# A change to a kernel

A Trainium2 kernel in Tile. Each change is traced through the code before it is run; then its result is given, and at the end why.

## The inputs

From the reference program:

~~~python
D_MODEL = 2048
BATCH = 1
SEQ = 128
DEPTH = 1
DEC_BATCH = 1
DEC_SEQ = 256
PAST_LEN = 128
GRID_W = 64
D_MIX = D_MODEL
D_HY = D_MIX // 2
HY_ORDER = 2
HY_SHORT = 3
HY_BANDS = 16
HY_EMB_DIM = 1 + 2 * HY_BANDS
HY_FILTER_HIDDEN = 64
HY_SIN_FREQ = 1.0
HY_WINDOW_SHIFT = 0.05
HY_DECAY_MIN = 3.07
HY_DECAY_MAX = 15.35
D_GDN = D_MIX - D_HY
GDN_HEADS = 8
GDN_DK = D_GDN // GDN_HEADS
GDN_DV = D_GDN // GDN_HEADS
GDN_SHORT = 3
GDN_CHUNK = 64
W_IN_COLS = 3 * D_HY + 4 * D_GDN + 4 * GDN_HEADS
D_FF = 5632
N_MOD = 9
RMS_EPS = 1e-6
POS_BASE = 10000.0
kernel_name = 'hyena_gdn_macaron_prefix_flow_step'
~~~

The reference program's inputs, by name, type and shape:

~~~text
x_prompt: float32 [1, 128, 2048]
x_sample: float32 [1, 256, 2048]
state_gdn: float32 [1, 1, 2, 8, 128, 128]
c: float32 [1, 2048]
c_ctx: float32 [2048]
ada_w: float32 [1, 2048, 18432]
ada_b: float32 [1, 18432]
norm_pre: float32 [1, 3, 2048]
norm_post: float32 [1, 3, 2048]
ffn_wg: float32 [1, 2, 2048, 5632]
ffn_wu: float32 [1, 2, 2048, 5632]
ffn_wd: float32 [1, 2, 5632, 2048]
w_in: float32 [1, 2048, 7200]
w_out: float32 [1, 2048, 2048]
hy_conv_w: float32 [1, 3, 3072]
hy_f_w1: float32 [1, 33, 64]
hy_f_b1: float32 [1, 64]
hy_f_w2: float32 [1, 64, 64]
hy_f_b2: float32 [1, 64]
hy_f_w3: float32 [1, 64, 4096]
hy_decay: float32 [1, 2, 1024]
hy_bias: float32 [1, 2, 1024]
hy_out_norm: float32 [1, 1024]
gdn_conv_w: float32 [1, 3, 3072]
gdn_a_log: float32 [1, 2, 8]
gdn_dt_bias: float32 [1, 2, 8]
gdn_o_norm: float32 [1, 128]
~~~

## The kernel

This version passes the check below. Parts that the changes do not touch are left out, as marked.

~~~python
import itertools
import math
from contextlib import ExitStack
import ml_dtypes
import numpy as np
import concourse.bass as bass
import concourse.tile as tile
from concourse import mybir
F32 = mybir.dt.float32
F32R = mybir.dt.float32r
BF16 = mybir.dt.bfloat16
AF = mybir.ActivationFunctionType
ALU = mybir.AluOpType
PSUM = bass.MemoryType.PSUM
DRAM = bass.MemoryType.DRAM
P = 128
D = 2048
KT = D // P
NP_ = 128
NS = 256
T = NP_ + NS
FF = 5632
NBLK = FF // 512
NMOD = 9
DH = 1024
HEADS = 8
EPS = 1e-6
GRID_W = 64
BANDS = 16
HID = 64
LEVELS = (2, 4, 8, 16, 32, 64)
SEG = ((0, NP_), (NP_, T))
_IN = ["x_prompt", "x_sample", "state_gdn", "c", "c_ctx", "ada_w", "ada_b", "norm_pre", "norm_post",
# ... lines 34 to 36 left out
_OUT = [(1, NP_, D), (1, NS, D), (1, 1, 2, HEADS, 128, 128)]
def constants():
    f4 = np.float32
    c = {}
    quarter = D // 4
    rows = NS // GRID_W
    r = np.repeat(np.arange(rows, dtype=f4), GRID_W)
    col = np.tile(np.arange(GRID_W, dtype=f4), rows)
    om = (f4(1.0) / np.power(f4(10000.0), np.arange(quarter, dtype=f4) / f4(quarter))).astype(f4)
    ar = (r[:, None] * om[None]).astype(np.float64)
    ac = (col[:, None] * om[None]).astype(np.float64)
    fr = np.concatenate([np.sin(ar), np.cos(ar)], axis=-1)[::GRID_W]
    fc = np.concatenate([np.sin(ac), np.cos(ac)], axis=-1)[:GRID_W]
    c["postok"] = np.concatenate([np.repeat(fr, GRID_W, axis=0), np.tile(fc, (rows, 1))], axis=1).astype(f4)
    by_feature = lambda a: a.T.reshape(8, P, -1).transpose(1, 0, 2).reshape(P, -1)
    c["pos"] = np.concatenate([by_feature(fr), by_feature(fc)], axis=1).astype(f4)
    i = np.arange(P)
    ident = np.eye(P)
    ones = np.ones((P, P))
    c["base"] = np.concatenate([ident, ones], axis=1).astype(f4)
    tri_f = (i[:, None] <= i[None, :]) * 1.0
    tri_b = (i[:, None] >= i[None, :]) * 1.0
    strict_f = (i[:, None] > i[None, :]) * 1.0
    strict_b = (i[:, None] < i[None, :]) * 1.0
    lv = np.zeros((P, len(LEVELS), P))
    for a, n in enumerate(LEVELS):
        blk, half = i // (2 * n), (i // n) % 2
        lv[:, a, :] = (blk[:, None] == blk[None, :]) & (half[:, None] != half[None, :])
    one = np.zeros((P, 2, P))
    one[:, 0, :] = -1.0 * ((i[:, None] % 2 == 0) & (i[None, :] == i[:, None] + 1))
    one[:, 1, :] = -1.0 * ((i[:, None] % 2 == 1) & (i[None, :] == i[:, None] - 1))
    c["tri"] = np.concatenate([tri_f, tri_b, strict_f, strict_b], axis=1).astype(f4)
    c["lv"] = np.concatenate([one.reshape(P, -1), lv.reshape(P, -1)], axis=1).astype(ml_dtypes.bfloat16)
    def dft(n, t, f):
        ang = math.pi * ((t[:, None] * (2 * f[None, :] + 1)) % (4 * n)) / (2 * n)
        fwd = np.concatenate([np.cos(ang), -np.sin(ang)], axis=1)
        return fwd, np.concatenate([np.cos(ang).T, -np.sin(ang).T], axis=1) / n
    fwd, inv = zip(dft(NP_, i, i), dft(NS, 2 * i, i), dft(NS, 2 * i + 1, i))
    c["fwd"] = np.concatenate(fwd, axis=1).astype(f4)
    c["inv"] = np.concatenate(inv, axis=1).astype(f4)
    feats, tt = [], []
    for n, part in ((NP_, np.arange(NP_)), (NS, np.arange(0, NS, 2)), (NS, np.arange(1, NS, 2))):
        idx = part.astype(f4)
        t = idx / f4(n - 1)
        bands = np.arange(1, BANDS + 1, dtype=f4)
        ang = (f4(2.0 * math.pi / n) * idx[:, None] * bands[None, :]).astype(f4).astype(np.float64)
        feats.append(np.concatenate([t[:, None], np.cos(ang), np.sin(ang)], axis=-1).T)
        tt.append(t)
    c["feats"] = np.concatenate(feats, axis=1).astype(f4)
    c["tneg"] = -np.stack(tt, axis=1).astype(f4)
    return c
class Builder:
    def __init__(self, ctx, tc, ins, outs):
        self.ctx, self.tc, self.nc = ctx, tc, tc.nc
        self.I, self.O = ins, outs
        self.side, self.rate, self.credit, self.gate, self.gd, self.hold = None, 0.0, 0.0, [], {}, None
    def pool(self, stack, name, bufs=1, **kw):
        return stack.enter_context(self.tc.tile_pool(name=name, bufs=bufs, **kw))
    def aux(self, name="aux"):
        return self.psa.tile([P, 512], F32, tag="aux", name=name)
    def acc(self):
        return self.psm.tile([P, T], F32, tag="mm", name="mm")
    def split(self, hi, lo, src, eng=None):
        self.nc.scalar.copy(out=hi, in_=src)
        return (eng or self.nc.vector).tensor_tensor(out=lo, in0=src, in1=hi, op=ALU.subtract)
    def unit(self, src, cols=256, spare=None):
        nk = src.shape[0] // P
        self.credit += self.rate
        while self.credit >= 1.0 and self.side is not None:
            self.credit -= 1.0
            if next(self.side, self) is self:
                self.side = None
        raw = self.wp.tile([P, 4, 256], F32, tag="raw", name="raw", bufs=3)
        if spare is None:
            hi = self.wp.tile([P, 4, 256], F32R, tag="hi", name="hi", bufs=3)
            lo = self.wp.tile([P, 4, 256], F32R, tag="lo", name="lo", bufs=3)
        else:
            hi, lo = (spare.tile([P, 4, 256], F32R, tag="aw", name=n, bufs=2) for n in ("hi", "lo"))
        if cols > 256:
            raw, hi, lo = (a.rearrange("p k n -> p (k n)").rearrange("p (k n) -> p k n", n=cols) for a in (raw, hi, lo))
        with ExitStack() as st:
            for i in self.gate:
                st.enter_context(self.tc.issue_after(i))
            if self.hold is not None:
                if self.hold[0] <= 0:
                    st.enter_context(self.tc.issue_after(self.hold[1]))
                self.hold[0] -= 1
            self.nc.sync.dma_start(out=raw[:, :nk, :cols], in_=src.rearrange("(k p) n -> p k n", p=P))
            self.split(hi[:, :nk, :cols], lo[:, :nk, :cols], raw[:, :nk, :cols])
        return hi, lo
    def mm3(self, out, w, k, c, xh, xl, first, last):
        hi, lo = w
        t = self.nc.tensor
        t.matmul(out, hi[:, k, c], xh, start=first, stop=False)
        t.matmul(out, hi[:, k, c], xl, start=False, stop=False)
        t.matmul(out, lo[:, k, c], xh, start=False, stop=last)
    def proj(self, mats, xh, xl, order=(0, 1, 2, 3)):
        mats = [(m + (256,))[:3] for m in mats]
        res = [[self.acc() for _ in range(max(1, m[2] // P))] for m in mats]
        for a, kg in enumerate(order):
            us = [self.unit(w[kg * 512:kg * 512 + 512, c0:c0 + n], n) for w, c0, n in mats]
            for k in range(4):
                kk = kg * 4 + k
                for pts, u, m in zip(res, us, mats):
                    for n, pt in enumerate(pts):
                        wd = min(P, m[2])
                        self.mm3(pt[:wd], u, k, slice(n * P, n * P + wd), xh[:, kk], xl[:, kk],
                                 a == 0 and k == 0, a == len(order) - 1 and k == 3)
        return res
    def setup(self):
        nc, I = self.nc, self.I
        cst = self.cst
        base = cst.tile([P, 256], F32, name="base")
        nc.scalar.dma_start(out=base, in_=I["base"])
        self.ident, self.ones = base[:, 0:P], base[:, P:2 * P]
        small = cst.tile([P, 4], F32, name="small")
        nc.vector.memset(small[:, 0:1], 2.0 ** -16)
# ... lines 154 to 156 left out
        self.pick = cst.tile([P, 2, 32], F32, name="pick")
        nc.gpsimd.memset(self.pick, 0.0)
        for v in range(2):
            nc.gpsimd.memset(self.pick[:, v, v:v + 1], 1.0)
        mh = cst.tile([P, 16], F32, name="mh")
        nc.vector.memset(mh, -0.5)
        self.mhalf = mh
        rows = [("c", I["c"].rearrange("b (r p) -> (b r) p", p=P), KT),
                ("cc", I["c_ctx"].rearrange("(r p) -> r p", p=P), KT),
                ("adab", I["ada_b"].rearrange("l (r p) -> (l r) p", p=P), 144),
# ... lines 167 to 172 left out
                ("gconv", I["gdn_conv_w"].rearrange("l j (r p) -> (l j r) p", p=P), 72)]
        tot, n0 = sum(n for _, _, n in rows), 2 * KT
        starts = [0] + list(range(n0, tot, P)) + [tot]
        vec = cst.tile([P, tot], F32, name="vec")
        rt = self.early(len(starts) - 1, P)
        self.vec = {}
        loads = []
# ... lines 180 to 193 left out
        def vectors(g):
            a, b = starts[g], starts[g + 1]
            pt = self.aux()
            nc.tensor.transpose(pt[:, :b - a], rt[:b - a, g, :], self.ident[:b - a, :b - a])
            nc.vector.tensor_copy(out=vec[:, a:b], in_=pt[:, :b - a])
        vectors(0)
        cs = cst.tile([P, KT, 32], F32, name="cs")
# ... lines 201 to 204 left out
        self.modT = cst.tile([P, NMOD, 2, KT], F32, name="modT")
# ... lines 206 to 217 left out
    def load_x(self, x):
        nc, I = self.nc, self.I
        rows = NS // GRID_W
        xt = self.big.tile([P, 3, D], F32, tag="b24", name="xtok")
# ... lines 222 to 227 left out
        pr = po[:, :8 * rows].rearrange("p (k r) -> p k r", k=8)
# ... lines 229 to 246 left out
    def first_mods(self, pool, x, hh, hl, work):
        nc = self.nc
        w = self.I["ada_w"][0][:, :2 * D].rearrange("r (m c) -> r m c", m=2)
        ab = pool.tile([P, 2, KT], F32, name="ab0")
# ... lines 251 to 253 left out
        for g in range(2):
            pa = self.psm.tile([P, 512], F32, tag="mm", name="ada")
            for kt in range(KT):
                aw = pool.tile([P, 2, DH], F32, tag="aw", name="aw", bufs=3)
# ... lines 258 to 282 left out
    def ada(self, m, pool, after=None):
        nc = self.nc
        w = self.I["ada_w"]
        acc = pool.tile([P, 2, D], F32, tag="acc", name="acc", bufs=1)
        for kt in range(KT):
            for hf in range(2):
                aw = pool.tile([P, DH], F32, tag="aw", name="aw", bufs=2)
# ... lines 290 to 306 left out
        sb = pool.tile([P, DH], F32, tag="aw", name="asb", bufs=2)[:, :512]
        nc.scalar.copy(out=sb, in_=pa)
        pt = self.aux()
# ... lines 310 to 317 left out
    def tokens(self, pool):
        nc, I = self.nc, self.I
        self.xt = self.big.tile([P, 3, D], F32, tag="b24", name="xt")
# ... lines 321 to 324 left out
        for t in (1, 2):
            for hf in range(2):
                c = slice(hf * DH, hf * DH + DH)
                e = pool.tile([P, DH], F32, tag="aw", name="pos", bufs=2)
# ... lines 329 to 331 left out
    def gate_rows(self, i):
        nc = self.nc
        pg = self.gp.tile([P, 2, KT], F32, tag="pg", name="pg", bufs=1)
        for v in range(2):
            nc.vector.tensor_tensor(out=pg[:, v], in0=self.modT[:, 3 * i + 2, v], in1=self.vec["post"][:, i * KT:i * KT + KT],
                                    op=ALU.mult)
        pt = self.aux()
        nc.tensor.transpose(pt[:2 * KT, :P], pg.rearrange("p v k -> p (v k)"), self.ident)
        sb = self.gp.tile([2 * KT, P], F32, tag="pgr", name="pgr", bufs=1)
        nc.scalar.copy(out=sb, in_=pt[:2 * KT, :P])
        self.gd[i] = self.dram.tile([2, KT, P], F32, name=f"gate{i}")
        nc.gpsimd.dma_start(out=self.gd[i].rearrange("v k f -> (v k) f"), in_=sb)
    def gate_load(self, i, pool):
        grow = pool.tile([P, 2, D], F32, tag="acc", name="grow", bufs=1)
        self.nc.gpsimd.dma_start(out=grow, in_=self.gd[i].rearrange("v k f -> v (k f)").partition_broadcast(P))
        return grow
    def drain_side(self):
        while self.side is not None:
            if next(self.side, self) is self:
                self.side = None
    def rms(self, pool, get, n, const, ring):
# ... lines 353 to 359 left out
        sb = ring()
        nc.vector.tensor_copy(out=sb, in_=ps[:, :T])
        pt = self.aux("tok")
        for t in range(3):
            nc.tensor.matmul(pt[:, t:t + 1], sb[:, t * P:t * P + P], const, start=True, stop=True)
        r = pool.tile([P, 2, 3], F32, tag="r6", name="r6", bufs=1)
# ... lines 366 to 368 left out
    def coef(self, pool, i):
        ab = pool.tile([P, 2, KT], F32, tag="ab", name="ab", bufs=2)
        g = self.vec["pre"][:, i * KT:i * KT + KT]
        for v in range(2):
            self.nc.vector.scalar_tensor_tensor(out=ab[:, v], in0=self.modT[:, 3 * i + 1, v], scalar=1.0, in1=g,
                                                op0=ALU.add, op1=ALU.mult)
        return ab
    def modulate(self, pool, i, k, ab, x, rb, hh, hl, eng=None):
        nc = self.nc
        h = pool.tile([P, T], F32, tag="h", name="h", bufs=3)
        nc.vector.tensor_tensor(out=h, in0=x[:, k], in1=rb[:, :T], op=ALU.mult)
        for v, (a, b) in enumerate(SEG):
            nc.scalar.activation(out=h[:, a:b], in_=h[:, a:b], func=AF.Identity,
                                 bias=self.modT[:, 3 * i, v, k:k + 1], scale=ab[:, v, k:k + 1])
        return self.split(hh[:, k], hl[:, k], h, eng)
    def operands(self):
        return (self.big.tile([P, KT, T], F32R, tag="b24", name="hh"),
                self.big.tile([P, KT, T], F32R, tag="b24", name="hl"))
    def spread(self, r):
        rb = self.aux("rb")
        for t in range(3):
            self.nc.tensor.matmul(rb[:, t * P:t * P + P], r[:, t:t + 1].to_broadcast([P, P]), self.ident, start=True, stop=True)
        return rb
    def norm_start(self, i, x, y, grow, hh=None, hl=None):
        nc = self.nc
        ss = self.gp.tile([P, 3, 3, 5], F32, tag="ss", name="ss", bufs=1)
        nc.vector.memset(ss, 0.0)
        nc.vector.memset(ss[:, :, 0, 4:5], D * EPS)
        self.f = dict(i=i, x=x, y=y, grow=grow, hh=hh, hl=hl, ss=ss, r={}, late=[], early=2 if i == 1 else 1)
        if hh is not None:
            self.f["ab"] = self.coef(self.gp, i)
    def post(self, t, q, src):
# ... lines 401 to 403 left out
        junk = self.gp.tile([P, 512], F32, tag="junk", name="junk", bufs=1)
        nc.scalar.activation(out=junk, in_=src, func=AF.Square, accum_out=ss[:, 0, q:q + 1])
        nc.vector.tensor_tensor(out=y, in0=src, in1=f["grow"][:, min(t, 1), c], op=ALU.mult)
        if f["hh"] is not None:
            junk = self.gp.tile([P, 512], F32, tag="junk", name="junk", bufs=1)
            nc.scalar.activation(out=junk, in_=y, func=AF.Square, accum_out=ss[:, 2, q:q + 1])
            junk = self.gp.tile([P, 512], F32, tag="sx", name="junk", bufs=1)
            nc.vector.scalar_tensor_tensor(out=junk, in0=y, scalar=2.0, in1=f["x"][:, t, c], op0=ALU.mult, op1=ALU.mult,
                                           accum_out=ss[:, 1, q:q + 1])
    def factors(self, t):
        nc, f = self.nc, self.f
        st = nc.vector.scalar_tensor_tensor
        r = self.gp.tile([P, 5], F32, tag="r5", name="r5", bufs=3)
# ... lines 417 to 425 left out
    def chunk(self, q, t):
# ... lines 427 to 429 left out
        c, ts = slice(q * 512, q * 512 + 512), slice(t * P, t * P + P)
# ... lines 431 to 433 left out
        pt = self.aux()
        for k in range(4):
            nc.tensor.transpose(pt[:, k * P:k * P + P], y[:, k * P:k * P + P], self.ident)
        h = self.gp.tile([P, 4, P], F32, tag="h", name="h", bufs=3)
        first, last, late = (q, t) == (0, 2), (q, t) == (3, 2), q == 0 and t < 2
# ... lines 439 to 483 left out
    def by_token(self, steps, finish, spare=None):
        pts = [self.psm.tile([P, 512], F32, tag="mm", name="mt") for t in range(3)]
# ... lines 486 to 506 left out
    def ffn(self, l, x, hh, hl, ada, last=False):
        nc = self.nc
        wg, wu, wd = (self.I[n][0, l] for n in ("ffn_wg", "ffn_wu", "ffn_wd"))
        yacc = self.big.tile([P, 3, D], F32, tag="b24", name="yacc")
        def down(js, gs):
            end = js[-1] == NBLK - 1
            for db in range(4):
# ... lines 514 to 516 left out
                def finish(t, pt):
                    y = yacc[:, t, c]
                    if end:
                        new = self.gp.tile([P, 512], F32, tag="ysum", name="ysum", bufs=2)
                        nc.vector.tensor_tensor(out=new, in0=pt, in1=y, op=ALU.add)
                        self.post(t, db, new)
                        if db == 3:
                            self.done(t)
                    elif js[0] == 0:
                        nc.vector.tensor_copy(out=y, in_=pt)
                    else:
                        nc.vector.tensor_tensor(out=y, in0=pt, in1=y, op=ALU.add)
                self.by_token(steps, finish, ada if end and db == 3 else None)
        def up_gate(j):
            gh = self.gp.tile([P, 4, T], F32R, tag="gh", name="gh", bufs=2)
            gl = self.gp.tile([P, 4, T], F32R, tag="gl", name="gl", bufs=2)
            for pp in range(2):
# ... lines 534 to 540 left out
                for n in range(2):
                    i = pp * 2 + n
                    sg = self.sg.tile([P, T], F32, tag="sg", name="sg", bufs=2)
                    nc.scalar.activation(out=sg, in_=pg[n], func=AF.Silu)
                    gt = self.sg.tile([P, T], F32, tag="gt", name="gt", bufs=2)
# ... lines 546 to 561 left out
        return hh, hl
    def sine(self, out, x, bias):
        nc = self.nc
        n = x.shape[0]
# ... lines 566 to 578 left out
    def filters(self, pool, loads):
# ... lines 580 to 590 left out
        tn = pool.tile([P, 3], F32, tag="tn", name="tn")
        nc.scalar.dma_start(out=tn, in_=I["tneg"])
        def last_layer(o, half):
            w3 = pool.tile([P, 2, 512], F32, tag="w3", name="w3", bufs=1)
            c0 = o * DH + half * 512
            for r in range(2):
                nc.gpsimd.dma_start(out=w3[r * HID:r * HID + HID],
                                    in_=I["hy_f_w3"][0].rearrange("h (d c) -> h d c", d=2)[:, :, c0:c0 + 512])
            return w3
        turns = [(o, half) for o in range(2) for half in range(2)]
        w3 = last_layer(*turns[0])
        slot = self.big.tile([P, 6, 2, 512], F32, tag="b24", name="slot")
# ... lines 603 to 609 left out
        h2 = pool.tile([P, T], F32, tag="h2", name="h2")
# ... lines 611 to 616 left out
        ha = pool.tile([P, T], F32R, tag="ha", name="ha")
        hb = pool.tile([P, T], F32R, tag="hb", name="hb")
        nc.scalar.copy(out=ha, in_=h2)
# ... lines 620 to 624 left out
        self.nrm = cst.tile([P, 2, 2, 8], F32, name="nrm")
        self.spec = self.dram.tile([2, 4, P, 3, 2, 256], F32, name="spec")
        tt = nc.vector.tensor_tensor
        for i, (o, half) in enumerate(turns):
            cs = slice(half * 512, half * 512 + 512)
            wf = pool.tile([P, 2, 512], F32R, tag="wf", name="wf", bufs=1)
# ... lines 631 to 635 left out
            ab = pool.tile([P, 3, 512], F32, tag="fab", name="fab", bufs=1)
            hsd = []
            for t in range(3):
                win = pool.tile([P, 512], F32, tag="win", name="win", bufs=2)
                nc.scalar.activation(out=win, in_=dec[:, o, cs], func=AF.Exp, scale=tn[:, t:t + 1])
                hf = []
                for d in range(2):
# ... lines 643 to 646 left out
                    h = pool.tile([P, 512], F32, tag=f"fh{d}", name="fh", bufs=1)
# ... lines 648 to 660 left out
            for j in range(4):
                js = slice(j * P, j * P + P)
                nc.tensor.matmul(pn[:, j:j + 1], ab[:, 0, js], self.ones[:, :1], start=True, stop=True)
                for t in (1, 2):
                    nc.tensor.matmul(pn[:, 4 + j:5 + j], ab[:, t, js], self.ones[:, :1], start=t == 1, stop=t == 2)
            nc.vector.reciprocal(out=self.nrm[:, o, :, half * 4:half * 4 + 4], in_=pn[:, :8].rearrange("p (g c) -> p g c", g=2))
            def put(slot, ev):
                for qq in range(2):
                    nc.scalar.dma_start(out=self.spec[o, half * 2 + qq, :, slot], in_=ev[:, :, qq * 256:qq * 256 + 256])
            ev = pool.tile([P, 2, 512], F32, tag="fev", name="fev", bufs=2)
            for e in range(2):
                pt = self.aux()
                nc.tensor.matmul(pt, fwd[:, 0, e * P:e * P + P], hsd[0][:, e], start=True, stop=True)
                nc.scalar.copy(out=ev[:, e], in_=pt)
            put(2, ev)
            yield
            lo, hi = (pool.tile([P, 2, 512], F32, tag="fev", name="fev", bufs=2) for _ in range(2))
            for e in range(2):
                pp = [self.aux(), self.aux()]
                for k in range(2):
                    nc.tensor.matmul(pp[k], fwd[:, 1 + k, e * P:e * P + P], hsd[1 + k][:, e], start=True, stop=True)
                nc.scalar.copy(out=lo[:, e], in_=pp[0])
                x, y = (pp[1], lo[:, e]) if e else (lo[:, e], pp[1])
                tt(out=hi[:, e], in0=x, in1=y, op=ALU.subtract)
                tt(out=lo[:, e], in0=lo[:, e], in1=pp[1], op=ALU.add)
            put(0, lo)
            put(1, hi)
            yield
    def conv3(self, u, pt, w):
        nc = self.nc
        nc.scalar.activation(out=u, in_=pt, func=AF.Identity, scale=w(1))
        for a, b in SEG:
            nc.vector.scalar_tensor_tensor(out=u[:, a + 1:b], in0=pt[:, a:b - 1], scalar=w(0), in1=u[:, a + 1:b],
                                           op0=ALU.mult, op1=ALU.add)
            nc.vector.scalar_tensor_tensor(out=u[:, a:b - 1], in0=pt[:, a + 1:b], scalar=w(2), in1=u[:, a:b - 1],
                                           op0=ALU.mult, op1=ALU.add)
    def gates(self, pl, pt):
        nc, I = self.nc, self.I
        sb = pl.tile([32, T], F32, tag="gsb", name="gsb")
        nc.scalar.copy(out=sb, in_=pt[:32, :])
        ta = self.aux()
        for t in range(3):
            nc.tensor.transpose(ta[:, t * 32:t * 32 + 32], sb[:, t * P:t * P + P], self.ident[:32, :32])
        v = ta[:, :96].rearrange("p (t d a h) -> p t d a h", t=3, d=2, a=2)
        prm = pl.tile([P, 2, 2, HEADS], F32, tag="gprm", name="gprm")
        nc.sync.dma_start(out=prm[:, 0], in_=I["gdn_a_log"][0].partition_broadcast(P))
        nc.sync.dma_start(out=prm[:, 1], in_=I["gdn_dt_bias"][0].partition_broadcast(P))
        nc.scalar.activation(out=prm[:, 0], in_=prm[:, 0], func=AF.Exp)
        mk = lambda nm: pl.tile([P, 2, 3, HEADS], F32, tag=nm, name=nm)
        x, e, s, s2, g, beta = (mk(n) for n in ("gx", "ge", "gs", "gs2", "gg", "gbeta"))
        tt, ts, st = nc.vector.tensor_tensor, nc.vector.tensor_scalar, nc.vector.scalar_tensor_tensor
        for d in range(2):
            tt(out=x[:, d], in0=v[:, :, d, 0, :], in1=prm[:, 1, d:d + 1, :].to_broadcast([P, 3, HEADS]), op=ALU.add)
            ts(out=beta[:, d], in0=v[:, :, d, 1, :], scalar1=-80.0, scalar2=None, op0=ALU.max)
        nc.scalar.activation(out=beta, in_=beta, func=AF.Exp, scale=-1.0)
        ts(out=beta, in0=beta, scalar1=1.0, scalar2=None, op0=ALU.add)
        nc.vector.reciprocal(out=beta, in_=beta)
        nc.scalar.activation(out=e, in_=x, func=AF.Abs)
        ts(out=e, in0=e, scalar1=80.0, scalar2=None, op0=ALU.min)
        nc.scalar.activation(out=e, in_=e, func=AF.Exp, scale=-1.0)
        ts(out=s, in0=e, scalar1=2.0, scalar2=None, op0=ALU.add)
        nc.vector.reciprocal(out=s, in_=s)
        tt(out=s, in0=s, in1=e, op=ALU.mult)
        tt(out=s2, in0=s, in1=s, op=ALU.mult)
        ts(out=e, in0=s2, scalar1=2.0 / 17.0, scalar2=2.0 / 15.0, op0=ALU.mult, op1=ALU.add)
        for n in (13, 11, 9, 7, 5, 3, 1):
            tt(out=e, in0=e, in1=s2, op=ALU.mult)
            ts(out=e, in0=e, scalar1=2.0 / n, scalar2=None, op0=ALU.add)
        tt(out=e, in0=e, in1=s, op=ALU.mult)
        st(out=g, in0=x, scalar=0.0, in1=e, op0=ALU.max, op1=ALU.add)
        for d in range(2):
            st(out=g[:, d], in0=g[:, d], scalar=-1.0, in1=prm[:, 0, d:d + 1, :].to_broadcast([P, 3, HEADS]),
               op0=ALU.mult, op1=ALU.mult)
        pc = self.aux()
        for d in range(2):
            gd = g[:, d].rearrange("p t h -> p (t h)")
            nc.tensor.matmul(pc[:, d * 24:d * 24 + 24], self.tri[d], gd, start=True, stop=True)
        nc.tensor.matmul(pc[:, 48:96], self.ones, g.rearrange("p d t h -> p (d t h)"), start=True, stop=True)
        flat = lambda a: a.rearrange("p d t h -> p (d t h)")
        egc, egl, ekd = (mk(n) for n in ("egc", "egl", "ekd"))
        cp = mk("gcp")
        nc.vector.tensor_copy(out=flat(cp), in_=pc[:, 0:48])
        tt(out=flat(ekd), in0=pc[:, 48:96], in1=flat(cp), op=ALU.subtract)
        nc.scalar.activation(out=flat(egc), in_=pc[:, 0:48], func=AF.Exp)
        nc.scalar.activation(out=flat(egl), in_=pc[:, 48:96], func=AF.Exp)
        nc.scalar.activation(out=ekd, in_=ekd, func=AF.Exp)
        negc = mk("negc")
        ts(out=negc, in0=egc, scalar1=-1.0, scalar2=None, op0=ALU.mult)
        self.gates_of = dict(g=g, beta=beta, egc=egc, egl=egl, ekd=ekd, negc=negc)
    def gdn_pair(self, pl, p, hh, hl, out):
        nc, I = self.nc, self.I
        tt, ts, st = nc.vector.tensor_tensor, nc.vector.tensor_scalar, nc.vector.scalar_tensor_tensor
        mm = nc.tensor.matmul
        win = I["w_in"][0]
        gcv = self.vec["gconv"]
        if p == 0:
            self.gbuf = self.big.tile([P, 2, 8, T], F32, tag="b24", name="gbuf")
        gb = self.gbuf[:, p % 2]
        qkv = gb[:, 0:4].rearrange("p (i h) t -> p i h t", i=2)
        ktok = gb[:, 4:6].rearrange("p a (b k) -> p (a b) k", k=P).rearrange("p (t h) k -> p t h k", t=3)
        vtok = gb[:, 6:8].rearrange("p a (b k) -> p (a b) k", k=P).rearrange("p (t h) k -> p t h k", t=3)
        vT = pl.tile([P, 2, T], F32, tag="vT", name="vT", bufs=1)
        for i in range(3):
            pts, = self.proj([(win, 3 * DH + i * DH + p * 256)], hh, hl)
            for n in range(2):
                u = qkv[:, i, n] if i < 2 else vT[:, n]
                tile_i = i * 8 + p * 2 + n
                self.conv3(u, pts[n], lambda j: gcv[:, j * 24 + tile_i:j * 24 + tile_i + 1])
                th = pl.tile([P, T], F32, tag="th", name="th", bufs=2)
                nc.scalar.activation(out=th, in_=u, func=AF.Tanh)
                st(out=u, in0=th, scalar=1.0, in1=u, op0=ALU.add, op1=ALU.mult)
            if i == 0:
                yield
            if i != 1:
                continue
            pn = self.aux("pn")
            for m in range(4):
                sq = pl.tile([P, T], F32, tag="th", name="gsq", bufs=2)
                nc.scalar.activation(out=sq, in_=qkv[:, m // 2, m % 2], func=AF.Square)
                mm(pn[32 * m:32 * m + 32, :T], self.ones[:, :32], sq, start=True, stop=True)
            sq = pl.tile([P, T], F32, tag="th", name="gsq", bufs=2)
            nc.scalar.copy(out=sq, in_=pn[:, :T])
            for t in range(3):
                nc.tensor.transpose(pn[:, t * P:t * P + P], sq[:, t * P:t * P + P], self.ident)
            nk = pl.tile([P, 2, 3, 2], F32, tag="nk", name="nk", bufs=2)
            rk = pl.tile([P, 2, 3, 2], F32, tag="rk", name="rk", bufs=2)
            fl = lambda a: a.rearrange("p i t h -> p (i t h)")
            ts(out=nk, in0=pn[:, :T].rearrange("p (t i n c) -> p i t n c", t=3, i=2, n=2)[:, :, :, :, 0], scalar1=EPS, scalar2=None, op0=ALU.add)
            nc.gpsimd.tensor_tensor(out=fl(rk), in0=fl(nk), in1=self.mhalf[:, :12], op=ALU.pow)
            tt(out=nk, in0=nk, in1=rk, op=ALU.mult)
            sqk = nk[:, 1]
            hs = slice(2 * p, 2 * p + 2)
            g = {k: v[:, :, :, hs] for k, v in self.gates_of.items()}
            sc = pl.tile([P, 3, 2, 3, 2], F32, tag="sc", name="sc", bufs=2)
            cj, bk, kd_s = sc[:, 0], sc[:, 1], sc[:, 2]
            for d in range(2):
                tt(out=bk[:, d], in0=g["beta"][:, d], in1=rk[:, 1], op=ALU.mult)
                tt(out=cj[:, d], in0=bk[:, d], in1=rk[:, 1], op=ALU.mult)
                tt(out=kd_s[:, d], in0=g["ekd"][:, d], in1=rk[:, 1], op=ALU.mult)
            yield
        for i, dst in ((1, ktok), (2, vtok)):
            for n in range(2):
                pt = self.aux()
                for t in range(3):
                    nc.tensor.transpose(pt[:, t * P:t * P + P], (qkv[:, 1, n] if i == 1 else vT[:, n])[:, t * P:t * P + P],
                                        self.ident)
                src = pt[:, :T].rearrange("p (t k) -> p t k", t=3)
                if i == 1:
                    nc.scalar.copy(out=dst[:, :, n], in_=src)
                else:
                    tt(out=dst[:, :, n], in0=src, in1=sqk[:, :, n:n + 1].to_broadcast([P, 3, P]), op=ALU.mult)
        out.update(p=p, qkv=qkv, ktok=ktok, vtok=vtok, g=g, cj=cj, bk=bk, kd_s=kd_s, rk=rk, hs=hs)
        yield
    def gdn_scan(self, pl, c, ymix):
        nc, I = self.nc, self.I
        tt, ts, st = nc.vector.tensor_tensor, nc.vector.tensor_scalar, nc.vector.scalar_tensor_tensor
        mm = nc.tensor.matmul
        p, qkv, ktok, vtok, g, cj, bk, kd_s, rk, hs = (
            c[k] for k in ("p", "qkv", "ktok", "vtok", "g", "cj", "bk", "kd_s", "rk", "hs"))
        dts, att = self.gdn_inverse(pl, qkv, g, cj, rk)
        def vnew(t_of, rhs):
            pv = self.aux("pv")
            for d in range(2):
                for h in range(2):
                    u = d * 2 + h
                    mm(pv[:, u * P:u * P + P], dts[t_of(d)][:, u], rhs(d, h), start=True, stop=True)
            vn = pl.tile([P, 4, P], F32, tag="vn", name="vn", bufs=2)
            for d in range(2):
                tt(out=vn[:, 2 * d:2 * d + 2], in0=pv[:, d * 256:d * 256 + 256].rearrange("p (h v) -> p h v", h=2),
                   in1=bk[:, d, t_of(d)].unsqueeze(2).to_broadcast([P, 2, P]), op=ALU.mult)
            return vn
        def state(t_of, vn, old):
            kd = pl.tile([P, 4, P], F32, tag="kd", name="kd", bufs=1)
# ... lines 834 to 837 left out
            for u in range(4):
                mm(pS[:, u * P:u * P + P], kd[:, u], vn[:, u], start=True, stop=True)
            S = pl.tile([P, 4, P], F32, tag="S", name="S", bufs=2)
            if old is None:
                nc.scalar.copy(out=S, in_=pS.rearrange("p (u v) -> p u v", u=4))
            else:
                for d in range(2):
                    for h in range(2):
                        u = d * 2 + h
                        st(out=S[:, u], in0=old[:, u], scalar=g["egl"][:, d, t_of(d), h:h + 1], in1=pS[:, u * P:u * P + P],
                           op0=ALU.mult, op1=ALU.add)
            return S
        osum = pl.tile([P, 3, 2, P], F32, tag="osum", name="osum", bufs=2)
        z0 = lambda d: 0
        vn = vnew(z0, lambda d, h: vtok[:, 0, h])
        po = self.aux("po")
        for h in range(2):
            for d in range(2):
                mm(po[:, h * P:h * P + P], att[0][:, d * 2 + h], vn[:, d * 2 + h], start=d == 0, stop=d == 1)
        nc.scalar.copy(out=osum[:, 0], in_=po[:, :256].rearrange("p (h v) -> p h v", h=2))
        S = state(z0, vn, None)
        for d in range(2):
            nc.gpsimd.dma_start(out=self.O[2][0, 0, d, hs].rearrange("h k v -> k h v"), in_=S[:, 2 * d:2 * d + 2])
        S = pl.tile([P, 4, P], F32, tag="S", name="S", bufs=2)
        for d in range(2):
            nc.gpsimd.dma_start(out=S[:, 2 * d:2 * d + 2], in_=I["state_gdn"][0, 0, d, hs].rearrange("h k v -> k h v"))
        for step in range(2):
# ... lines 865 to 872 left out
            v2 = pl.tile([P, 4, P], F32, tag="kd", name="v2", bufs=1)
            qs = pl.tile([P, 4, P], F32, tag="qs", name="qs", bufs=1)
# ... lines 875 to 893 left out
            if step == 0:
                S = state(t_of, vn, S)
        def finish():
            ss = pl.tile([P, 3, 3, 2], F32, tag="ss", name="ss", bufs=2)
            rq, ssum, fac = ss[:, 0], ss[:, 1], ss[:, 2]
            ts(out=rq, in0=rk[:, 0], scalar1=P ** -0.5, scalar2=None, op0=ALU.mult)
            for t in range(3):
                for h in range(2):
                    junk = pl.tile([P, P], F32, tag="junk", name="junk", bufs=1)
                    nc.scalar.activation(out=junk, in_=osum[:, t, h], func=AF.Square, accum_out=ssum[:, t, h:h + 1])
            tt(out=fac, in0=rq, in1=rq, op=ALU.mult)
            tt(out=fac, in0=fac, in1=ssum, op=ALU.mult)
            ts(out=fac, in0=fac, scalar1=1.0 / P, scalar2=EPS, op0=ALU.mult, op1=ALU.add)
            f6 = lambda a: a.rearrange("p t h -> p (t h)")
            nc.gpsimd.tensor_tensor(out=f6(fac), in0=f6(fac), in1=self.mhalf[:, :6], op=ALU.pow)
            tt(out=fac, in0=fac, in1=rq, op=ALU.mult)
            tt(out=osum, in0=osum, in1=fac.unsqueeze(3).to_broadcast([P, 3, 2, P]), op=ALU.mult)
            for h in range(2):
                pt = self.aux()
                for t in range(3):
                    nc.tensor.transpose(pt[:, t * P:t * P + P], osum[:, t, h], self.ident)
                y = ymix[:, 2 * p + h]
                st(out=y, in0=pt[:, :T], scalar=self.vec["onorm"], in1=y, op0=ALU.mult, op1=ALU.mult)
        return finish
    def gdn_gate(self, pl, p, hh, hl, ymix):
        nc = self.nc
        z, = self.proj([(self.I["w_in"][0], 6 * DH + p * 256)], hh, hl)
        for n in range(2):
            zs = pl.tile([P, T], F32, tag="th", name="zs", bufs=2)
            nc.scalar.activation(out=zs, in_=z[n], func=AF.Tanh, scale=0.5)
            nc.vector.scalar_tensor_tensor(out=ymix[:, 2 * p + n], in0=zs, scalar=1.0, in1=z[n], op0=ALU.add, op1=ALU.mult)
    def gdn_inverse(self, pl, qkv, g, cj, rk):
        nc = self.nc
        mm = nc.tensor.matmul
        tt, ts, st = nc.vector.tensor_tensor, nc.vector.tensor_scalar, nc.vector.scalar_tensor_tensor
        ats, atts, dts, dms, ps = [], [], [], [], []
        for t in range(3):
            tok = slice(t * P, t * P + P)
            pe = self.aux("pe")
            gm = pl.tile([P, 4, P], F32, tag="gm", name="gm", bufs=1)
            for d in range(2):
                for h in range(2):
                    u = d * 2 + h
                    ts(out=gm[:, u], in0=self.strict[d], scalar1=g["g"][:, d, t, h:h + 1], scalar2=None, op0=ALU.mult)
                    mm(pe[:, u * P:u * P + P], gm[:, u], self.tri[d], start=True, stop=True)
            et = pl.tile([P, 4, P], F32, tag="et", name="et", bufs=1)
            nc.scalar.activation(out=et, in_=pe.rearrange("p (u i) -> p u i", u=4), func=AF.Exp)
            for d in range(2):
                sgn = 1 if d == 0 else -1
                nc.gpsimd.affine_select(out=et[:, 2 * d:2 * d + 2], in_=et[:, 2 * d:2 * d + 2], pattern=[[0, 2], [sgn, P]],
                                        compare_op=ALU.is_ge, fill=0.0, base=0, channel_multiplier=-sgn)
            pg = self.aux("pg")
            for h in range(2):
                mm(pg[:, h * 256:h * 256 + 256], qkv[:, 1, h, tok], qkv[:, 0:2, h, tok], start=True, stop=True)
            at, ao, att = self.ring["at"](), self.ring["zc"](), self.ring["att"]()
            for d in range(2):
                for h in range(2):
                    u = d * 2 + h
                    st(out=(ao if d else at)[:, h], in0=pg[:, h * 256 + P:h * 256 + 256], scalar=cj[:, d, t, h:h + 1],
                       in1=et[:, u], op0=ALU.mult, op1=ALU.mult)
                    st(out=att[:, u], in0=pg[:, h * 256:h * 256 + P], scalar=rk[:, 1, t, h:h + 1], in1=et[:, u],
                       op0=ALU.mult, op1=ALU.mult)
            tt(out=at, in0=at, in1=ao, op=ALU.add)
            dt, dm = self.ring["dt"](), self.ring["dm"]()
            for d in range(2):
                tt(out=dt[:, 2 * d:2 * d + 2], in0=at, in1=self.one[:, d:d + 1].to_broadcast([P, 2, P]), op=ALU.mult)
            nc.gpsimd.tensor_tensor(out=dt, in0=dt, in1=self.ident.unsqueeze(1).to_broadcast([P, 4, P]), op=ALU.add)
            for lst, x in ((ats, at), (atts, att), (dts, dt), (dms, dm)):
                lst.append(x)
        ps = []
        for t in range(3):
            pt = self.aux("pb")
            for u in range(4):
                nc.tensor.transpose(pt[:, u * P:u * P + P], dts[t][:, u], self.ident)
            nc.scalar.copy(out=dms[t], in_=pt.rearrange("p (u i) -> p u i", u=4))
            ps.append([pt[:, c:c + 2 * P].rearrange("p (h i) -> p h i", h=2) for c in (0, 2 * P)])
        def mix(x, s, swap, h=None):
            o, n, step = x.offset, P // s // 2, s + 2 * P
            if swap:
                o, step = o + 2 * P, s - 2 * P
            if h is None:
                n *= 2
            else:
                o += h * P
            return bass.AP(x.tensor, o, [list(x.ap[0]), [2 * s, n], [step, 2], [1, s]])
        def blocks(x, s):
            return x.rearrange("p h (b k s) -> p (h b) k s", k=2, s=s)
# ... lines 981 to 1005 left out
        self.last = last.ins
        return dts, atts
    def long_conv(self, pl, u, o, q):
        nc = self.nc
        mm = nc.tensor.matmul
        tt, st = nc.vector.tensor_tensor, nc.vector.scalar_tensor_tensor
        sp = pl.tile([P, 3, 2, 256], F32, tag="sp", name="sp", bufs=1)
        nc.sync.dma_start(out=sp, in_=self.spec[o, q])
        tok = pl.tile([P, 3, 256], F32, tag="tok", name="tok", bufs=2)
# ... lines 1015 to 1024 left out
        pts = []
# ... lines 1026 to 1031 left out
        nc.scalar.copy(out=uf[:, 0], in_=pe)
        nc.scalar.copy(out=uf[:, 2], in_=pts[2])
# ... lines 1034 to 1036 left out
        w = pl.tile([P, 3, 256], F32, tag="w", name="w", bufs=1)
# ... lines 1038 to 1058 left out
    def hyena(self, pl, gt, hh, hl, ymix, x, xd):
# ... lines 1060 to 1062 left out
        cv = pl.tile([P, 2, 3, 2 * P], F32, tag="cv", name="cv")
# ... lines 1064 to 1068 left out
        self.hbuf = self.big.tile([P, 2, 2, 3, 2, 256], F32, tag="b24", name="hbuf")
        self.turn = 0
        cur = {}
        def part(i, q, pts=None):
            if pts is None:
                pts, = self.proj([(win, i * DH + q * 256)], hh, hl)
            u = pl.tile([P, 2, T], F32, tag=f"hx{min(i, 1)}", name="hx", bufs=3)
# ... lines 1076 to 1091 left out
        _, rb = self.rms(pl, lambda k: ymix[:, k], 8, self.c_dh, lambda: pl.tile([P, T], F32, tag="sq", name="sq", bufs=5))
# ... lines 1093 to 1096 left out
    def run(self):
        nc, tc, ctx, I = self.nc, self.tc, self.ctx, self.I
        self.cst = self.pool(ctx, "cst")
        self.wp = self.pool(ctx, "wp")
        self.dram = self.pool(ctx, "dram", space=DRAM)
        self.big = self.pool(ctx, "big", bufs=4)
        x = self.big.tile([P, KT, T], F32, tag="b24", name="x")
        xd = self.dram.tile([P, 3, D], F32, name="xd")
        y = None
        gst = ExitStack()
        with ExitStack() as st:
# ... lines 1108 to 1111 left out
            with ExitStack() as s2:
                sp = self.pool(s2, "start")
                tmp = self.big.tile([P, KT * T], F32, tag="b24", name="early")
                used = [0]
                def early(*shape):
                    n = math.prod(shape)
                    used[0] += n
                    a = tmp[:, used[0] - n:used[0]]
                    return a if len(shape) == 1 else a.rearrange("p (a b) -> p a b", a=shape[0])
                self.early = early
                setup = self.setup()
# ... lines 1123 to 1126 left out
                def tokens():
                    next(setup)
                    yield
                    for _ in load:
                        yield
                    self.xx, r = self.rms(self.cst, lambda k: x[:, k], KT, self.c_d,
                                          itertools.cycle([early(T) for _ in range(3)]).__next__)
                    rb = early(T)
                    nc.vector.tensor_copy(out=rb, in_=r[:, :T])
                    nc.vector.tensor_scalar(out=self.xx, in0=self.xx, scalar1=float(D), scalar2=None, op0=ALU.mult)
                    yield rb
# ... lines 1138 to 1145 left out
                def rest():
                    yield from self.tokens(ap)
                    for m in range(2, NMOD - 1):
                        yield from self.ada(m, ap)
                self.side, self.rate, self.credit = rest(), (7 + 32.0 * 6) / 230.0, 0.0
                hh, hl = self.ffn(0, lambda: self.xt, hh, hl, ap)
                self.rate = 0.0
            s1.close()
            gt = self.pool(gst, "gtab")
            tab = gt.tile([P, 4 * P], F32, name="tab")
            nc.sync.dma_start(out=tab, in_=I["tri"])
            self.tri = [tab[:, 0:P], tab[:, P:2 * P]]
            self.strict = [tab[:, 2 * P:3 * P], tab[:, 3 * P:4 * P]]
            lv = gt.tile([P, 2 + len(LEVELS), P], BF16, name="lv")
            nc.sync.dma_start(out=lv, in_=I["lv"].rearrange("p (a c) -> p a c", c=P))
            self.one, self.lv = lv[:, 0:2], lv[:, 2:]
            ymix = self.big.tile([P, KT, T], F32, tag="b24", name="ymix")
            with ExitStack() as s2:
                self.hyena(self.pool(s2, "hy"), gt, hh, hl, ymix, self.xt, xd)
            yd = self.dram.tile([P, 8, T], F32, name="yd")
            for k in range(8):
                nc.gpsimd.dma_start(out=yd[:, k], in_=ymix[:, k])
        with ExitStack() as st:
            self.psm = self.pool(st, "psm2", bufs=4, space=PSUM)
            self.psa = self.pool(st, "psa2", bufs=4, space=PSUM)
            with ExitStack() as s2:
                s2.enter_context(gst)
                pl = self.pool(s2, "gdn")
                yg = self.big.tile([P, KT, T], F32, tag="b24", name="yg")
                more = yg[:, 8:].rearrange("p a (b c) -> p (a b) c", c=P).rearrange("p (n u) c -> p n u c", u=4)
                self.ring = {}
                for i, (nm, u, n, extra) in enumerate((("at", 2, 3, 0), ("dm", 4, 2, 1), ("dt", 4, 4, 2), ("att", 4, 4, 2),
                                                       ("zc", 2, 3, 0), ("up", 2, 3, 0))):
                    own = pl.tile([P, n, u, P], F32, tag=nm, name=nm)
# ... lines 1180 to 1185 left out
                def gate(p):
                    self.gdn_gate(pl, p, hh, hl, yg)
                    ends[p]()
# ... lines 1189 to 1200 left out
                yh = self.big.tile([P, KT, T], F32R, tag="b24", name="yh")
                yl = self.big.tile([P, KT, T], F32R, tag="b24", name="yl")
# ... lines 1203 to 1213 left out
            yo = self.big.tile([P, 3, D], F32, tag="b24", name="yo")
            x = self.big.tile([P, 3, D], F32, tag="b24", name="x")
# ... lines 1216 to 1222 left out
                def finish(t, pt):
                    if db == 1:
                        self.post(t, 0, yo[:, t, :512])
                    self.post(t, db, pt)
                    if db == 3:
                        self.done(t)
# ... lines 1229 to 1231 left out
def program(tc, ins, outs):
    with ExitStack() as ctx:
        Builder(ctx, tc, ins, outs).run()
def kernel(**inputs):
# ... lines 1236 to 1241 left out
    for name, a in given.items():
        a = np.ascontiguousarray(a)
        arrays[f"in_{name}_dram"] = a
        ins[name] = nc.dram_tensor(f"in_{name}_dram", a.shape, mybir.dt.from_np(a.dtype), kind="ExternalInput").ap()
    for i, shape in enumerate(_OUT):
        outs.append(nc.dram_tensor(f"out_{i}_dram", shape, F32, kind="ExternalOutput").ap())
# ... lines 1248 to 1252 left out
~~~

## The check

Each version is built for the chip and then run in the instruction-level simulator with its race detector on. The run must end, and the outputs must be finite and agree with the reference within bounds. A version can fail by a data race, a semaphore race, a deadlock, NaN or inf, wrong values, a read of memory that it has not written, or a refusal by the build. The simulator fills memory that was never written with NaN and refuses most reads of bytes that still belong to an earlier tile. Tile gives a tile its slot at its first write; tiles of one tag take their slots in the order in which the code first writes them, while other ready work may be reordered; a deadlock over slots is found when the kernel is built.

## Change 1, to the kernel above

~~~diff
--- before.py
+++ after.py
@@ -56,8 +56,6 @@
     c["base"] = np.concatenate([ident, ones], axis=1).astype(f4)
     tri_f = (i[:, None] <= i[None, :]) * 1.0
     tri_b = (i[:, None] >= i[None, :]) * 1.0
-    strict_f = (i[:, None] > i[None, :]) * 1.0
-    strict_b = (i[:, None] < i[None, :]) * 1.0
     lv = np.zeros((P, len(LEVELS), P))
     for a, n in enumerate(LEVELS):
         blk, half = i // (2 * n), (i // n) % 2
@@ -65,7 +63,7 @@
     one = np.zeros((P, 2, P))
     one[:, 0, :] = -1.0 * ((i[:, None] % 2 == 0) & (i[None, :] == i[:, None] + 1))
     one[:, 1, :] = -1.0 * ((i[:, None] % 2 == 1) & (i[None, :] == i[:, None] - 1))
-    c["tri"] = np.concatenate([tri_f, tri_b, strict_f, strict_b], axis=1).astype(f4)
+    c["tri"] = np.concatenate([tri_f, tri_b], axis=1).astype(f4)
     c["lv"] = np.concatenate([one.reshape(P, -1), lv.reshape(P, -1)], axis=1).astype(ml_dtypes.bfloat16)
     def dft(n, t, f):
         ang = math.pi * ((t[:, None] * (2 * f[None, :] + 1)) % (4 * n)) / (2 * n)
@@ -109,9 +107,12 @@
         raw = self.wp.tile([P, 4, 256], F32, tag="raw", name="raw", bufs=3)
         if spare is None:
             hi = self.wp.tile([P, 4, 256], F32R, tag="hi", name="hi", bufs=3)
-            lo = self.wp.tile([P, 4, 256], F32R, tag="lo", name="lo", bufs=3)
+            lo = self.wp.tile([P, 4, 256], F32R, tag="lo", name="lo", bufs=3) if cols != 32 else None
         else:
             hi, lo = (spare.tile([P, 4, 256], F32R, tag="aw", name=n, bufs=2) for n in ("hi", "lo"))
+        if cols == 32:
+            hi = hi.rearrange("p k n -> p (k n)").rearrange("p (k n) -> p k n", n=64)
+            pair, hi, lo = hi, hi[:, :, :32], hi[:, :, 32:]
         if cols > 256:
             raw, hi, lo = (a.rearrange("p k n -> p (k n)").rearrange("p (k n) -> p k n", n=cols) for a in (raw, hi, lo))
         with ExitStack() as st:
@@ -123,7 +124,7 @@
                 self.hold[0] -= 1
             self.nc.sync.dma_start(out=raw[:, :nk, :cols], in_=src.rearrange("(k p) n -> p k n", p=P))
             self.split(hi[:, :nk, :cols], lo[:, :nk, :cols], raw[:, :nk, :cols])
-        return hi, lo
+        return (pair[:, :, :64], None) if cols == 32 else (hi, lo)
     def mm3(self, out, w, k, c, xh, xl, first, last):
         hi, lo = w
         t = self.nc.tensor
@@ -138,10 +139,13 @@
             for k in range(4):
                 kk = kg * 4 + k
                 for pts, u, m in zip(res, us, mats):
+                    first, last = a == 0 and k == 0, a == len(order) - 1 and k == 3
+                    if u[1] is None:
+                        self.nc.tensor.matmul(pts[0][:64], u[0][:, k], xh[:, kk], start=first, stop=False)
+                        self.nc.tensor.matmul(pts[0][:64], u[0][:, k], xl[:, kk], start=False, stop=last)
+                        continue
                     for n, pt in enumerate(pts):
-                        wd = min(P, m[2])
-                        self.mm3(pt[:wd], u, k, slice(n * P, n * P + wd), xh[:, kk], xl[:, kk],
-                                 a == 0 and k == 0, a == len(order) - 1 and k == 3)
+                        self.mm3(pt, u, k, slice(n * P, n * P + P), xh[:, kk], xl[:, kk], first, last)
         return res
     def setup(self):
         nc, I = self.nc, self.I
@@ -696,11 +700,13 @@
                                            op0=ALU.mult, op1=ALU.add)
     def gates(self, pl, pt):
         nc, I = self.nc, self.I
-        sb = pl.tile([32, T], F32, tag="gsb", name="gsb")
-        nc.scalar.copy(out=sb, in_=pt[:32, :])
+        sb = pl.tile([64, T], F32, tag="gsb", name="gsb")
+        nc.scalar.copy(out=sb, in_=pt[:64, :])
+        both = pl.tile([64, 32], F32, tag="both", name="both")
+        nc.vector.tensor_tensor(out=both, in0=self.ident[:64, :32], in1=self.ident[:64, 32:64], op=ALU.add)
         ta = self.aux()
         for t in range(3):
-            nc.tensor.transpose(ta[:, t * 32:t * 32 + 32], sb[:, t * P:t * P + P], self.ident[:32, :32])
+            nc.tensor.matmul(ta[:, t * 32:t * 32 + 32], sb[:, t * P:t * P + P], both, start=True, stop=True)
         v = ta[:, :96].rearrange("p (t d a h) -> p t d a h", t=3, d=2, a=2)
         prm = pl.tile([P, 2, 2, HEADS], F32, tag="gprm", name="gprm")
         nc.sync.dma_start(out=prm[:, 0], in_=I["gdn_a_log"][0].partition_broadcast(P))
@@ -746,7 +752,16 @@
         nc.scalar.activation(out=ekd, in_=ekd, func=AF.Exp)
         negc = mk("negc")
         ts(out=negc, in0=egc, scalar1=-1.0, scalar2=None, op0=ALU.mult)
-        self.gates_of = dict(g=g, beta=beta, egc=egc, egl=egl, ekd=ekd, negc=negc)
+        ngc = mk("ngc")
+        ts(out=ngc, in0=cp, scalar1=-1.0, scalar2=None, op0=ALU.mult)
+        pr = self.aux()
+        nc.tensor.transpose(pr[:48, :P], flat(cp), self.ident)
+        rows = pl.tile([48, P], F32, tag="grows", name="grows")
+        nc.scalar.copy(out=rows, in_=pr[:48, :P])
+        gc = self.dram.tile([48, P], F32, name="gc")
+        nc.gpsimd.dma_start(out=gc, in_=rows)
+        self.gc = gc.rearrange("(d t h) i -> t d h i", d=2, t=3)
+        self.gates_of = dict(beta=beta, egc=egc, egl=egl, ekd=ekd, negc=negc, ngc=ngc)
     def gdn_pair(self, pl, p, hh, hl, out):
         nc, I = self.nc, self.I
         tt, ts, st = nc.vector.tensor_tensor, nc.vector.tensor_scalar, nc.vector.scalar_tensor_tensor
@@ -817,7 +832,7 @@
         mm = nc.tensor.matmul
         p, qkv, ktok, vtok, g, cj, bk, kd_s, rk, hs = (
             c[k] for k in ("p", "qkv", "ktok", "vtok", "g", "cj", "bk", "kd_s", "rk", "hs"))
-        dts, att = self.gdn_inverse(pl, qkv, g, cj, rk)
+        dts, att = self.gdn_inverse(pl, p, qkv, g, cj, rk)
         def vnew(t_of, rhs):
             pv = self.aux("pv")
             for d in range(2):
@@ -922,22 +937,20 @@
             zs = pl.tile([P, T], F32, tag="th", name="zs", bufs=2)
             nc.scalar.activation(out=zs, in_=z[n], func=AF.Tanh, scale=0.5)
             nc.vector.scalar_tensor_tensor(out=ymix[:, 2 * p + n], in0=zs, scalar=1.0, in1=z[n], op0=ALU.add, op1=ALU.mult)
-    def gdn_inverse(self, pl, qkv, g, cj, rk):
+    def gdn_inverse(self, pl, p, qkv, g, cj, rk):
         nc = self.nc
         mm = nc.tensor.matmul
         tt, ts, st = nc.vector.tensor_tensor, nc.vector.tensor_scalar, nc.vector.scalar_tensor_tensor
         ats, atts, dts, dms, ps = [], [], [], [], []
         for t in range(3):
             tok = slice(t * P, t * P + P)
-            pe = self.aux("pe")
-            gm = pl.tile([P, 4, P], F32, tag="gm", name="gm", bufs=1)
+            et = pl.tile([P, 4, P], F32, tag="et", name="et", bufs=3)
+            for d in range(2):
+                nc.gpsimd.dma_start(out=et[:, 2 * d:2 * d + 2], in_=self.gc[t, d, 2 * p:2 * p + 2].partition_broadcast(P))
             for d in range(2):
                 for h in range(2):
                     u = d * 2 + h
-                    ts(out=gm[:, u], in0=self.strict[d], scalar1=g["g"][:, d, t, h:h + 1], scalar2=None, op0=ALU.mult)
-                    mm(pe[:, u * P:u * P + P], gm[:, u], self.tri[d], start=True, stop=True)
-            et = pl.tile([P, 4, P], F32, tag="et", name="et", bufs=1)
-            nc.scalar.activation(out=et, in_=pe.rearrange("p (u i) -> p u i", u=4), func=AF.Exp)
+                    nc.scalar.activation(out=et[:, u], in_=et[:, u], func=AF.Exp, bias=g["ngc"][:, d, t, h:h + 1])
             for d in range(2):
                 sgn = 1 if d == 0 else -1
                 nc.gpsimd.affine_select(out=et[:, 2 * d:2 * d + 2], in_=et[:, 2 * d:2 * d + 2], pattern=[[0, 2], [sgn, P]],
@@ -1152,10 +1165,9 @@
                 self.rate = 0.0
             s1.close()
             gt = self.pool(gst, "gtab")
-            tab = gt.tile([P, 4 * P], F32, name="tab")
+            tab = gt.tile([P, 2 * P], F32, name="tab")
             nc.sync.dma_start(out=tab, in_=I["tri"])
             self.tri = [tab[:, 0:P], tab[:, P:2 * P]]
-            self.strict = [tab[:, 2 * P:3 * P], tab[:, 3 * P:4 * P]]
             lv = gt.tile([P, 2 + len(LEVELS), P], BF16, name="lv")
             nc.sync.dma_start(out=lv, in_=I["lv"].rearrange("p (a c) -> p a c", c=P))
             self.one, self.lv = lv[:, 0:2], lv[:, 2:]
~~~

### Trace

1. Hunks in order.
- constants: `strict_f`, `strict_b` dropped; `tri` becomes [128, 256].
- `unit`: for `cols == 32` no `lo` tile; `hi` viewed as [128, 16, 64], columns 0:32 hi, 32:64 lo; returns `(pair, None)`.
- `proj`: new branch, two matmuls into `pts[0][:64]` (tag "mm"); `wd` removed.
- `gates`: `gsb` [64, T], new `both` [64, 32], transposes into `ta` replaced by matmuls.
- `gates` end: `ngc`, aux tile `pr`, `grows` [48, 128], DRAM `gc`; key `g` leaves `gates_of`.
- `gdn_scan`: passes `p`.
- `gdn_inverse`: `pe`, `gm` removed; `et` bufs 3, filled by DMA from `gc`, then Exp in place with bias `ngc`.
- `run`: `tab` [128, 256]; `self.strict` removed.

2. Constants and removed names. `tab` and `c["tri"]` both have 256 columns; `self.tri` reads 0:128 and 128:256. The only printed readers of `self.strict` and `g["g"]` are the removed line of `gdn_inverse`. Lines 865 to 872, 875 to 893 and 981 to 1005 are left out and are not judged.

3. `unit` with `cols == 32`. `src` is 512 rows, so `nk` = 4. The tile holds 4·256 = 1024 elements per partition, viewed as 16 rows of 64. `split` writes `hi[:, :4, :32]` = pair columns 0:32 on ScalarE and `lo[:, :4, :32]` = pair columns 32:64 on VectorE, from `raw[:, :4, :32]`. Does the matmul read unwritten bytes? It reads `u[0][:, k]` for k = 0..3, elements 64k to 64k+63, last 192..255. All 256 are written by `split`; rows 4..15 are never read. The VectorE subtract reads `hi` from the same tile it writes, in disjoint columns, after the ScalarE copy that Tile tracks. Skipping a "lo" allocation lowers the demand on that ring.

4. `proj` branch. `res` gives `max(1, 32 // 128)` = 1 accumulator. The stationary operand is [128, 64], the moving `xh[:, kk]` is [128, 384]; the output is partitions 0..63, 384 fp32 columns = 1536 bytes, inside a 2 KiB bank. Trip a=0, k=0: `start=True` on the xh matmul only; a=1, k=2: neither flag; a=3, k=3: `stop=True` on the xl matmul. That is 32 matmuls, one group in its own tile. Partitions 0..31 hold hi·(xh+xl), partitions 32..63 hold lo·(xh+xl); their sum is the old three terms plus lo·xl. For other matrices `wd` was 128 whenever `m[2]` ≥ 128; the printed calls use the default 256, and the call that feeds `gates` is left out.

5. `gates` head. `pt[:64]` is fully written by step 4. `both[r, c] = ident[r, c] + ident[r, 32 + c]` is 1 for r = c and r = c + 32. Both VectorE inputs start at partition 0, so the two-quadrant hang rule does not apply. The matmul gives `ta[token, t*32 + c] = sb[c, token] + sb[c + 32, token]`, contraction over 64 partitions, both operands fp32 from partition 0. Three `start=True` matmuls share a bank, columns 0:32, 32:64, 64:96; none accumulates on another, so cleared bits do no harm. `v` keeps its layout.

6. `gc`. `cp` is [128, 2, 3, 8], flat 48 columns in (d t h) order, written by `tensor_copy(out=flat(cp), in_=pc[:, 0:48])`. The transpose gives `pr[:48, :128]`, copied to `rows`, stored to `gc`, viewed with h = 48 / 6 = 8. `ngc = -cp`. The aux tiles in `gates` are now `ta`, `pc`, `pr`; `ta` is last read by the `x` and `beta` lines, which depend on neither later tile, so the ring can turn. `gates` is printed taking `gt`-like pool `pl` and must precede `gdn_pair`, which reads `gates_of`; `gc` is a DRAM pool tile like `gd` and `spec`, so Tile places the completion wait between store and load.

7. New `et` fill. For p=0, t=0, d=0: rows 0,1 of `gc`; d=1: rows 24,25. For p=3, t=2, d=1: rows 24+16+6 = 46, 47, the last two. Each DMA writes [128, 2, 128], both together all of `et`. The DMAs and `affine_select` share the GpSimd queue. With bufs 3, trips t = 0,1,2 take three slots; the next pair's DMA needs the `st` readers of the earlier `et` done, which need only earlier instructions, `affine_select` among them, so no cycle forms. Space in pool "gdn": `et` grows from 2048 to 6144 bytes, `gm` frees 2048, net +2048. Elsewhere `both` 128, `grows` 512, `ngc` 192, `tab` −1024. The total cannot be formed from the printed lines.

8. Values kept by the mask. `cp[j] = sum over k ≤ j of g[k]` for d=0, from `tri_f`. The old exponent was `pe[j, i] = sum over k of strict[k, j]·g[k]·tri[k, i]`, the sum over j < k ≤ i, equal to cp[i] − cp[j] for i ≥ j. The new one is `et[j, u, i] = gc[i] + ngc[j]` = cp[i] − cp[j]. `affine_select` with `sgn` = 1 keeps i − j ≥ 0, so the kept half agrees. For d=1, `tri_b` gives suffix sums, and the kept half i ≤ j agrees likewise. The difference of two sums rounds worse than the direct sum: at magnitude 1000, about 1e-4 relative.

9. Values outside the mask. In the old code the sum over j < k ≤ i is empty for i < j, so the exponent was 0 and Exp wrote 1. In the new code the exponent for i < j, d=0, is −(sum over i < k ≤ j of g[k]). The line `st(out=g[:, d], in0=g[:, d], scalar=-1.0, in1=prm[:, 0, ...])` makes g = −softplus·exp(a_log) ≤ 0, so this exponent is positive. At j = 127, i = 0 it is the sum of 127 values of |g|. Does it overflow? fp32 exp overflows above about 88.7, which needs a mean |g| above 88.7 / 127 ≈ 0.70 in one of 48 (d, t, h) columns. Softplus at 0 is already 0.69, and the factor exp(a_log) multiplies it. No `min` precedes this Exp, whereas `gates` clamps its two open-ended Exp inputs with `scalar1=-80.0` and `scalar1=80.0`. The draws of `gdn_a_log` and `gdn_dt_bias` are not printed, so overflow follows from magnitudes, not from certain values. The Trainium skill, ScalarE activation tables, states that large inputs select a saturation cubic; it does not say what Exp returns there.

10. Path of the overflow. `affine_select` with `fill=0.0` replaces the masked entries by selection, so inf would not reach `at` or `att`. It still stands in `et` between the activation and the select, as the output of a ScalarE instruction, which is inf on the way.

11. Weighing. Steps 3 to 8 close: written bytes, one accumulation group, matching kept values. No fault is certain from the code alone. A refusal for SBUF space would come first but rests on about 2 KiB against an unknown total. The strongest finding is the unclamped positive exponent of step 9, met in the first `gdn_inverse` trip whose column sums beyond 88.7, independent of schedule. If the gates are small, or the select hides the inf, the version passes. The forecast is inf out of the Exp into `et`.

Verdict before the run: it produces NaN or inf (chance of passing: 36 in 100).

### Result

The version produced NaN or inf.

~~~text
NonfiniteError: dt.float32@et_13860_set+384:[[512, 128], [1, 128]]_acted has 120 nonfinite elements, 0.732421875%
~~~

## Trying a fix

Step 9 found this fault, and step 10 placed it ahead of the select. In `et`, rows of 512, offset 384 is u=3 (d=1, h=1); 120 of its 16384 results are nonfinite, 0.732421875%. The repair must cap the exponent before Exp; the later select cannot.

~~~diff
--- before.py
+++ after.py
@@ -951,5 +951,6 @@
                 for h in range(2):
                     u = d * 2 + h
-                    nc.scalar.activation(out=et[:, u], in_=et[:, u], func=AF.Exp, bias=g["ngc"][:, d, t, h:h + 1])
+                    ts(out=et[:, u], in0=et[:, u], scalar1=g["ngc"][:, d, t, h:h + 1], scalar2=0.0, op0=ALU.add, op1=ALU.min)
+            nc.scalar.activation(out=et, in_=et, func=AF.Exp)
             for d in range(2):
                 sgn = 1 if d == 0 else -1
~~~

The capped exponent is at most 0, so Exp stays within 0 to 1. Kept entries already have nonpositive exponents apart from rounding, and masked entries still become 0.0 in `affine_select`. No tile is added, and the build had already got past space and slots. What remains is a wrong value or a race that the first fault hid, chiefly rounding in the difference of two sums or the new `gc` loads; both look unlikely. Chance of passing: 88 in 100.

The patched version passed the check.

The pass confirms that the capped exponent removes the nonfinite results and that no second fault was hidden behind them; the patched version was not run on a chip. The patch cures the fault at its source and keeps the change whole. It gives up the bias add inside Exp for four VectorE instructions per trip, and its single Exp waits for both halves of `et` instead of starting on one.

## Why change 1 failed

The deciding rule comes from the message: a ScalarE activation's own output must be finite, whatever masks it later. Before the change, `self.strict[d]` times `self.tri[d]` left the exponent 0 in the masked half. Whether a chip is harmed by the overflow is unclear: `fill=0.0` is meant to replace those entries; not run.

The trace in hindsight. The forecast was right. Step 9's argument about the positive exponent decided it and holds, as does step 10's point that the inf stands in `et` before the select. Step 6's "taking `gt`-like pool `pl`" is a guess, since the call of `gates` is left out. Step 9's "its two open-ended Exp inputs" passes over a third in `gates`: `nc.scalar.activation(out=prm[:, 0], in_=prm[:, 0], func=AF.Exp)` takes `gdn_a_log` with no clamp. Step 9's closing remark, that what Exp returns for large inputs is left unstated, is too strong: the Trainium skill, ScalarE: Activation LUTs, says that `exp` overflows for inputs far on the positive side. Step 4 also rested on a left-out call, the one that feeds `gates`, and step 9 on unprinted draws of `gdn_a_log` and `gdn_dt_bias`. The first result settles that the exponents are large enough to overflow Exp, that the later select does not hide the inf from the check, and that the space growth of step 7 builds. The pass of the patched version, which keeps `bufs=3` for `et`, bears out steps 3 to 8: the values of the kept half stay within bounds.

To carry over. When a masked matmul that gave exponent 0 outside a triangle is replaced by a difference of cumulative sums, work out the sign and size of the exponent in the half that is masked only after Exp, and check for a clamp ahead of the Exp. The same holds for any ScalarE activation whose output is masked only by a later instruction: in this check that output must itself be finite.
